# A change to a kernel

A Trainium2 kernel in raw Bass. Each change is traced through the code before it is run; then its result is given, and at the end why.

## The inputs

From the reference program:

~~~python
D_MODEL = 2048
BATCH = 1
SEQ = 256
DEPTH = 1
DA_HEADS = 4
DA_HD = 64
DA_W = DA_HEADS * 2 * DA_HD
SW_HEADS = 8
SW_KV = 2
SW_HD = 64
WINDOW = 128
SW_QW = SW_HEADS * SW_HD
SW_KW = SW_KV * SW_HD
MB_HEADS = 8
MB_HD = 64
MB_W = MB_HEADS * MB_HD
MB_BLOCK = 256
MB_TOPK = 3
MB_CHUNK = 32
Q_BLOCK = 128
N_BUCKETS = 32
MAX_DIST = 128
N_ATT_HEADS = DA_HEADS + SW_HEADS + MB_HEADS
N_BRANCH = 3
IN_W = 3 * DA_W + SW_QW + 2 * SW_KW + 3 * MB_W + N_BRANCH * D_MODEL
D_FF = 5632
CONV_W = 3
EPS = 1e-6
DEPTH_2 = 2
N_MIXERS = 2
GRID_W = 64
N_META = 16
NORM_EPS = 1e-6
ATTN_HEADS = 16
ATTN_KV_HEADS = 8
ATTN_GROUP = ATTN_HEADS // ATTN_KV_HEADS
ATTN_HEAD_DIM = 128
ATTN_WIDTH = ATTN_HEADS * ATTN_HEAD_DIM
ATTN_KV_WIDTH = ATTN_KV_HEADS * ATTN_HEAD_DIM
ATTN_IN = 2 * ATTN_WIDTH + 2 * ATTN_KV_WIDTH
ROPE_THETA = 10000.0
ROPE_AXIS_DIM = ATTN_HEAD_DIM // 2
GLA_HEADS = 4
GLA_KEY_DIM = D_MODEL // 2
GLA_VALUE_DIM = D_MODEL
GLA_HEAD_K = GLA_KEY_DIM // GLA_HEADS
def setup_inputs(seed=0):
    out = dict(first_inputs(seed))
    for name, value in second_inputs(seed + 1).items():
        if name != "x":
            out[name + "_2"] = value
    return out
def setup_inputs(seed=0):
    import zlib
    import numpy as np
    out = dict(_drawn_inputs(seed))
    spreads = {}
    factors = {'sinks': 4.641,
     'post_ffn_g': 3.465,
     'post_norm_2': 3.469,
     'attn_q_norm_2': 8.0,
     'attn_k_norm_2': 8.0,
     'gla_gk_bias_2': 2.671,
     'gla_o_norm_2': 6.124}
    for name, (base, spread) in spreads.items():
        noise = np.random.default_rng([zlib.crc32(name.encode()), seed]).standard_normal(out[name].shape)
        drawn = base * np.exp(spread * noise) if base else spread * noise
        out[name] = __import__('jax').numpy.asarray(drawn.astype(out[name].dtype))
    for name, factor in factors.items():
        out[name] = (out[name] * factor).astype(out[name].dtype)
    return out
~~~

## The kernel

This version passes the check below. Parts that the changes do not touch are left out, as marked.

~~~python
import math
from contextlib import ExitStack
import numpy as np
import concourse.bass as bass
from concourse import mybir
F32 = mybir.dt.float32
F32R = mybir.dt.float32r
ALU = mybir.AluOpType
ACT = mybir.ActivationFunctionType
AX = mybir.AxisListType
P = 128
D = 2048
KD = D // P
TB = 256
TM = 16
T2 = TB + TM
# ... lines 17 to 29 left out
AT_HEADS, AT_KV, AT_HD = 16, 8, 128
# ... lines 31 to 94 left out
def two_blocks_kernel(nc, A, out):
    ctx = ExitStack()
    with ctx:
        place_at = [(nc.sbuf_base + 31) // 32 * 32]
        def sb(name, shape, dt=F32, at_=None):
            size = int(np.prod(shape[1:])) * 4
            off = place_at[0] if at_ is None else at_
            t = nc.alloc_sbuf_tensor_at(name, shape, dt, offset=off)
            if at_ is None:
                place_at[0] = off + (size + 31) // 32 * 32
            return t
# ... lines 106 to 126 left out
        msq_at = place_at[0]
# ... lines 128 to 134 left out
        hm = sb("hm", [P, KD, TM], at_=tmp_at + KD * TM * 4)
        mstat = sb("mstat", [P, 2, TM], at_=tmp_at + 2 * KD * TM * 4)
        xpart = sb("xpart", [P, 2, 3, 4], at_=tmp_at + 3 * T2 * 4)
        xterm = sb("xterm", [P, 2, 3], at_=tmp_at + 3 * T2 * 4 + 96)
        R2 = place_at[0] + (128 - place_at[0]) % 256
        LIMIT = nc.sbuf_usable_end
        def region(*parts, base=None):
            off, made = R2 if base is None else base, []
            for name, shape, dt in parts:
                made.append(sb(name, shape, dt, at_=off))
                off += (int(np.prod(shape[1:])) * 4 + 31) // 32 * 32
            assert off <= LIMIT, (parts[0][0], off, LIMIT)
            return made
        def in_turns(ap):
            return ap.rearrange("p (h c) -> p c h", h=2)
        def halves(ap):
            return ap.rearrange("p (h c) -> p h c", h=2)
        def untwined(ap):
            return ap.rearrange("p (c h) -> p h c", h=2)
        def halves_of(ap):
            return ap.rearrange("p k (h c) -> p k h c", h=2)
        def untwined_of(ap):
            return ap.rearrange("p k (c h) -> p k h c", h=2)
        def parts_in_turns(ap):
            return ap.rearrange("p s (h c) -> p s c h", h=2)
        def parts_together(ap):
            return ap.rearrange("p (s c h) -> p h c s", s=2, h=2)
        def ha(t, k, c0, n):
            return t[:, k * AS + c0:k * AS + c0 + n]
        bias_at = R2 + 4 * (8 * TB * 2 + 4 * QKV + 4 * TB + 2 * TB + 2 * P)
        xn = sb("xn", [P, 2, D], at_=R2)
        mrow, prow, tabx, hots, line, lamv, xsum, xrstd = region(
            ("mrow", [TM, D], F32), ("prow", [P, PAR_GROUPS, P], F32),
            ("tabx", [N_BUCKETS + 1, N_HEADS], F32), ("hots", [N_BUCKETS + 1, 2, LINE], F32),
            ("line", [N_HEADS, 2, LINE], F32), ("lamv", [HD, 6], F32),
            ("xsum", [P, 2], F32), ("xrstd", [P, 2], F32), base=bias_at + N_HEADS * TB * 4)
        (qaT, kaT, vatok, qbT, kbT, vbtok, qcT, kcT, vctok, bias, yhi, ylo, sbias, prob, probT, osb, sinkb, sinkn, nmax, ssum,
         esink) = region(
            ("qaT", [P, 4, TB], F32), ("kaT", [P, 4, TB], F32), ("vatok", [P, 2, QKV], F32),
            ("qbT", [P, 4, TB], F32), ("kbT", [P, 2, TB], F32), ("vbtok", [P, 2, P], F32),
            ("qcT", [P, 4, TB], F32), ("kcT", [P, 4, TB], F32), ("vctok", [P, 2, QKV], F32),
            ("bias", [P, N_HEADS, TB], F32), ("yhi", [P, 12, TB], F32R), ("ylo", [P, 12, TB], F32R),
            ("sbias", [P, 2, 384], F32), ("prob", [P, 4, 384], F32), ("probT", [P, 2, 384], F32),
            ("osb", [P, 4, TB], F32), ("sinkb", [P, SW_HEADS], F32), ("sinkn", [P, SW_HEADS], F32), ("nmax", [P, 24, 2], F32),
            ("ssum", [P, 24, 2], F32), ("esink", [P, 8, 2], F32))
        osq = sb("osq", [P, 4, TB], F32, at_=bias_at)
        ors = sb("ors", [P, 4, TB], F32, at_=bias_at + 4096)
        yn = sb("yn", [P, 4, TB], F32, at_=bias_at + 8192)
        (gate,) = region(("gate", [P, 48, TB], F32))
        assert R2 + 48 * TB * 4 <= bias_at + N_HEADS * TB * 4
        mixtmp = sb("mixtmp", [P, 2, 4, TB], F32, at_=bias_at + N_HEADS * TB * 4 + 24 * TB * 4)
        YN_AT = [None, R2, act_at, R2 + 4 * KD * T2]
        GAIN_AT = [None, R2 + 4 * 2 * D, act_at + 4 * KD * AS, R2 + 4 * (KD * T2 + 2 * D)]
        XN_AT = [R2, R2 + 4 * 3 * D, R2 + 4 * (24 * T2 + 3 * 1024), R2 + 4 * (16 * T2 + 3 * D)]
        yn1, yn3 = (sb(f"yn{b}", [P, 2, D], at_=YN_AT[b]) for b in (1, 3))
        gain1, gain3 = (sb(f"gain{b}", [P, D], at_=GAIN_AT[b]) for b in (1, 3))
        yn2 = sb("yn2", [P, KD, AS], at_=YN_AT[2])
        gain2 = sb("gain2", [P, KD, AS], at_=GAIN_AT[2])
        xnorm = [xn] + [sb(f"xn{b}", [P, 2, D], at_=XN_AT[b]) for b in (1, 2, 3)]
        (yT,) = region(("yT", [P, KD, T2], F32))
        ghi, glo, pr = region(("ghi", [P, FT, TB], F32R), ("glo", [P, FT, TB], F32R), ("pr", [P, 2, TB], F32),
                              base=R2 + 64)
        cv = sb("cv", [P, 4, TB], F32, at_=tmp_at)
        rxdiag, rxrow = msq, rstd
        FIRST_GATED = 4
        qk2, v2, v2m, gs2, cos, sin, turned2, sq2, rs2, n2, nc2, nm2, sum2, vt2, pT3, z2_pad, z2hi_first, z2lo_first = region(
            ("qk2", [P, 24, T2], F32), ("v2", [P, 2, 1024], F32R), ("v2m", [P, 1024], F32R), ("gs2", [P, KD, T2], F32), ("cos", [P, T2], F32),
            ("sin", [P, T2], F32), ("turned2", [P, 2, T2], F32), ("sq2", [P, 2, T2], F32), ("rs2", [P, 2, T2], F32),
            ("n2", [P, 2, T2], F32), ("nc2", [P, 2, T2], F32), ("nm2", [P, AT_HEADS, 3], F32), ("sum2", [P, AT_HEADS, 3], F32), ("vt2", [P, 2, 4, T2], F32),
            ("pT3", [P, 2, T2], F32R), ("z2_pad", [P, 32 + 1216 - 2 * T2], F32), ("z2hi_first", [P, FIRST_GATED, AS], F32R), ("z2lo_first", [P, FIRST_GATED, AS], F32R))
        p2 = sb("p2", [P, 2, 3, T2], F32, at_=R2 + 4 * (24 * T2 + 3 * 1024 + KD * T2))
# ... lines 206 to 212 stand in the diff
                  [sb("v2_low10", [P, 512], F32R, at_=vt2_at + 4 * 512), sb("v2_low11", [P, 512], F32R, at_=vt2_at + 4 * 4 * T2)]]
        (gqk, v3, v3m, gg, maskf, maskb, reset, vt3, qdec, kinv, kendf, kendb, kfar, kback, sc, osq3, scm) = region(
            ("gqk", [P, 16, T2], F32), ("v3", [P, 2, D], F32), ("v3m", [P, D], F32R), ("gg", [P, KD, TB], F32), ("maskf", [P, P], F32),
            ("maskb", [P, P], F32), ("reset", [P, T2], F32), ("vt3", [P, 2, 4, T2], F32), ("qdec", [P, 2, 2, TB], F32),
            ("kinv", [P, 2, 2, TB], F32), ("kendf", [P, 2, T2], F32), ("kendb", [P, 2, TB], F32), ("kfar", [P, 2, 240], F32),
            ("kback", [P, 2, 192], F32), ("sc", [P, 2, TB], F32), ("osq3", [P, 4, TB], F32), ("scm", [P, TB], F32R))
        dec = sb("dec", [P, 2, 2, 4], F32, at_=tmp_at + 2 * T2 * 4)
        gate_at = R2 + 4 * (16 * T2 + 3 * D + KD * TB + 2 * P + T2 + 2 * 4 * T2)
        lrT = sb("lrT", [P, T2], F32R, at_=gate_at)
        up_at = R2 + 4 * (16 * T2 + 3 * D)
        up_w = sb("up_w", [2 * GL_RANK, 2, KT * P], F32, at_=up_at)
        up_parts = sb("up_parts", [P, 2, KT * P], F32R, at_=up_at + 4 * 2 * KT * P)
        zabs = sb("zabs", [P, 2, 4, T2], F32, at_=gate_at + 2 * T2 * 4 + 2 * KT * P * 4)
        z0_at = R2 + 4 * (16 * T2 + 3 * D + KD * TB + 2 * P + T2) + 192
        z0hi = sb("z0hi", [P, 4, TB], F32R, at_=z0_at)
        z0lo = sb("z0lo", [P, 4, TB], F32R, at_=z0_at + 4 * 4 * TB)
        yrow = sb("yrow", [P, 2, D], F32, at_=R2)
        orow = sb("orow", [P, 2, D], F32, at_=R2 + KD * T2 * 4)
        gainrow = sb("gainrow", [P, D], F32, at_=R2 + KD * T2 * 4 + 4 * 2 * D)
        ysum = sb("ysum", [P, 2, 4], F32, at_=tmp_at)
        yroot = sb("yroot", [P, 2], F32, at_=tmp_at + 32)
        bank = ctx.enter_context(nc.psum_tensor("bank", [P, 8, 512], F32))
        def rows_of(w, c0, width, k0, nk):
            return w.rearrange("(k p) n -> p k n", p=P)[:, k0:k0 + nk, bass.ds(c0, width)]
        w_in, w_out, w_up, w_down = A["w_in"][0], A["w_out"][0], A["w_up"][0], A["w_down"][0]
        w_o = [A["w_oa"][0], A["w_ob"][0], A["w_oc"][0]]
        attn_in, attn_out = A["attn_w_in_2"][0], A["attn_w_out_2"][0]
        gla_in, gla_out = A["gla_w_in_2"][0], A["gla_w_out_2"][0]
        lines_dram = nc.dram_tensor("bias_lines", [N_HEADS, LINE + 1], F32, kind="Internal").ap()
        park_dram = nc.dram_tensor("parked_x", [P, 2 * D], F32, kind="Internal").ap()
        def unit_tiles(ph, j):
            if ph == "kvb":
                return 4 * j, 4
            if ph == "oabc":
                return (2 * (j % 2), 2) if j % 8 < 4 else (j % 8 - 4, 1)
            if ph == "down":
                return (2 * (j % 24), 2) if j % 24 < 20 else (20 + j % 24, 1)
            if ph == "up":
                return 4 * (j % 8 // 2), 4
            if ph == "lr":
                return 0, KD
            return 2 * (j % 8), 2
        def chunk_of(ph, j):
            if ph == "kvb":
                return 0, j == 0, j == 3
            if ph == "oabc":
                return 3 * (j // 8) + min(j % 8 // 2, 2), j % 8 in (0, 2, 4), j % 8 in (1, 3, 7)
            if ph == "down":
                return j // 24, j % 24 == 0, j % 24 == 23
            if ph == "lr":
                return 0, True, True
            return j // 8, j % 8 == 0, j % 8 == 7
        def unit_width(u, i, n):
            if isinstance(i, int):
                u += i * n
                for ph in ("oabc", "down", "lr"):
                    if U0[ph] <= u < U0[ph] + TRIPS[ph] * UNITS[ph] and unit_tiles(ph, (u - U0[ph]) % UNITS[ph])[1] != 2:
                        return UNIT // 2
            return UNIT
        def is_rank_unit(u, i, n):
            return isinstance(i, int) and u + i * n == U0["lr"]
        def rank_columns(u, part):
            return whi[:, u % RING, :].rearrange("p (k s n) -> p k s n", k=KD, s=2)[:, :, part, :]
        def rank_rows(u):
            return raw[:, u % RAW, 0:UNIT // 2].rearrange("p (k n) -> p k n", k=KD)
        def unit_source(ph, i, j):
            k0, nk = unit_tiles(ph, j)
            def col(c, per):
                return at(c, i, per)
            if ph in ("qkva", "qkvc"):
                first = 0 if ph == "qkva" else 3 * QKV + QKV + 2 * P
# ... lines 284 to 329 left out
        qk_sq, qk_sum, qk_root, qk_rstd, qk_normed, qk_cos, qk_sin, qk_done = map(
            sem, "qk_sq qk_sum qk_root qk_rstd qk_normed qk_cos qk_sin qk_done".split())
# ... lines 332 to 335 left out
        x_parked, x_back, up_clear, z_sum, z_abs, z_min, z_exp, z_ln, z_sub, cum_ready, v3_turned, v3_taken = map(
            sem, "x_parked x_back up_clear z_sum z_abs z_min z_exp z_ln z_sub cum_ready v3_turned v3_taken".split())
# ... lines 338 to 343 left out
        for name, tiles in (("norm0", KD), ("mix", KD), ("norm1", KD), ("ff", FT), ("norm2", KD), ("z2", AT_HEADS),
# ... lines 345 to 366 left out
        def spare_rows(b, n):
            rows = bank[:, 4 + n, :] if b == 2 else xnorm[3][:, n // 2, 512 * (n % 2):512 * (n % 2) + 512]
            return rows.rearrange("p (k f) -> p k f", f=P)
# ... lines 370 to 410 left out
        def parts_of(s):
            h, second = divmod(s, 2)
            if h >= AT_HEADS:
                return ()
            return ((2,) if h % 2 == 0 else ()) if second else (0, 1)
        def parts_rows(q):
            return (P, P, 2 * TM)[q]
        def probs(h, q):
            return p2[0:parts_rows(q), (h // 2 if q == 2 else h) % 2, q, :]
# ... lines 420 to 435 left out
        def load_parameters(eng, first):
            for name, rows in PARAMS:
# ... lines 438 to 440 left out
                while r < rows:
                    g, p0 = divmod(PAR[name] + r, P)
                    m = min(rows - r, P - p0)
# ... lines 444 to 513 left out
        def _(act):
# ... lines 515 to 598 left out
            def rows_moments(b, c):
                for tt in range(2):
# ... lines 601 to 604 left out
                    for q, rows in ((0, x_rows(tt, 512 * c, 512)), (2, y_rows(b, tt, 512 * c, 512))):
                        act.wait_ge(xs_squared, N_XS[b] + 4 * c + 2 * tt + q // 2)
                        act.activation(spare_rows(b, 0), rows, ACT.Square, accum_out=xpart[:, tt, q, c:c + 1]).then_inc(xs_squared, 1)
# ... lines 608 to 826 left out
            def qk_norm(i, j):
                p, late = divmod(j, 2)
                if not late:
# ... lines 830 to 832 left out
                    act.activation(sq2[:, p % 2:p % 2 + 1, :], qk2[:, bass.ds(i * 4 + (p - 4), 1), :], ACT.Square)\
# ... lines 834 to 840 left out
            qk_out = feature_out(qk2, T2, ACT.Copy)
# ... lines 842 to 850 left out
            def values(s):
                for n, step in enumerate(VALUE_STEPS):
                    if s == step:
# ... lines 854 to 857 left out
                        else:
                            act.wait_ge(up_clear, 1)
                            act.activation(v2m[0:TM, i * 512:(i + 1) * 512], bank[0:TM, 7, :], ACT.Copy)
                            act.activation(v2m[32:32 + TM, i * 512:(i + 1) * 512], bank[0:TM, 7, :], ACT.Copy).then_inc(v2_taken, 1)
            def attend(s):
                h, second = divmod(s, 2)
                for q in parts_of(s):
                    rows = parts_rows(q)
# ... lines 866 to 868 left out
                    act.activation(probs(h, q), bank[0:rows, (4, 5, 4)[q], 0:T2], ACT.Exp,
                                   bias=nm2[0:rows, h, q:q + 1], accum_out=sum2[0:rows, h, q:q + 1]).then_inc(p2_ready, 1)
                if second and 1 <= h <= AT_HEADS:
# ... lines 872 to 882 left out
                    act.wait_ge(up_clear, 1)
# ... lines 884 to 888 left out
            def gated_hi(h):
                act.wait_ge(z2_ready, h + 1)
                act.activation(z2_part(0, h), qk2[:, h, :], ACT.Copy).then_inc(z2hi, 1)
# ... lines 892 to 919 left out
            def beside_gqk(i, j):
# ... lines 921 to 925 left out
                if j == 2:
                    act.wait_ge(up_clear, 2)
# ... lines 928 to 1059 left out
        def _(dve):
# ... lines 1061 to 1120 left out
            def start_step(i, j):
# ... lines 1122 to 1131 left out
                if j == 8:
# ... lines 1133 to 1136 left out
                    dve.tensor_scalar(qkgain[:, 0:AT_HEADS], column("attn_q_norm_2").to_broadcast([P, AT_HEADS]),
                                      AT_HD ** -0.5, None, ALU.mult).then_inc(lam_ready, 1)
                    dve.tensor_scalar(qkgain[:, AT_HEADS:], column("attn_k_norm_2").to_broadcast([P, AT_KV]), 1.0, None,
# ... lines 1140 to 1142 left out
            def rows_gained(b, c, tt):
# ... lines 1144 to 1146 left out
                rows, made, gain = bank[:, row_bank(b, c, tt), :], y_rows(b, tt, 512 * c, 512), gain_rows(b, 512 * c, 512)
                if b == 3:
                    y = dve.tensor_tensor(made, rows.rearrange("p (k f) -> p k f", f=P), gain, ALU.mult)
                else:
                    by_half = "p (h k) f -> p h k f"
                    y = dve.tensor_tensor(made.rearrange(by_half, h=2), rows.rearrange("p (k f h) -> p h k f", h=2, f=P),
# ... lines 1153 to 1488 left out
            def qk_norm(i, j):
# ... lines 1490 to 1500 left out
                dve.scalar_tensor_tensor(n2[:, p % 2:p % 2 + 1, :], qk2[:, bass.ds(i * 4 + (p - 4), 1), :],
                                         qkgain[:, bass.ds(i * 4 + (p - 4), 1)], rs2[:, p % 2:p % 2 + 1, :],
                                         ALU.mult, ALU.mult).then_inc(qk_normed, 1)
            def qk_rotate(p, i):
                head = qk2[:, bass.ds(i * 4 + (p - 4), 1), :]
                dve.wait_ge(qk_turned[p % 2], at(64 * (p // 2 - 1), i, 128))
                dve.tensor_tensor(head, turned2[:, p % 2:p % 2 + 1, :], sin[:, :].rearrange("p (o t) -> p o t", o=1),
                                  ALU.mult).then_inc(qk_sin, 1)
                dve.wait_ge(qk_sin, at(p - 3, i, 4))
                dve.wait_ge(qk_cos, at(p - 3, i, 4))
                dve.tensor_tensor(head, head, nc2[:, p % 2:p % 2 + 1, :], ALU.add).then_inc(qk_done, 1)
            def gated(h):
                dve.wait_ge(acc_free, 4 * C0["ag"] + h + 1)
                dve.wait_ge(o2_taken, h + 1)
                dve.tensor_tensor(qk2[:, h, :], qk2[:, h, :], gs2[:, h, :], ALU.mult).then_inc(z2_ready, 1)
            def attend(s):
                h, second = divmod(s, 2)
                for q in parts_of(s):
                    rows = parts_rows(q)
                    dve.wait_ge(s2_ready, part_number(h, q) + 1)
                    dve.tensor_reduce(nm2[0:rows, h, q:q + 1], bank[0:rows, (4, 5, 4)[q], 0:T2], AX.X, ALU.max, negate=True)\
                       .then_inc(max2_ready, 1)
                if not second and 2 <= h < AT_HEADS + 2:
                    hh = h - 2
                    dve.wait_ge(o2_ready, hh + 1)
                    dve.tensor_copy(halves(qk2[:, hh, :]), untwined(bank[:, 7, 0:T2])).then_inc(o2_taken, 1)
                if second and 1 <= h <= AT_HEADS:
                    hh = h - 1
                    dve.wait_ge(pT2_act, pT2_copies(hh - 1) + 1 if hh else 1)
                    if hh >= 2:
                        dve.wait_ge(o2_ready, hh - 1)
                    dve.tensor_tensor(pT2_low[hh % 2][:, :, 0:TB], bank[:, 6, :].rearrange("p (k t) -> p k t", k=2),
                                      pT2[:, hh % 2, 0:2, 0:TB].bitcast(F32), ALU.subtract).then_inc(pT2_dve, 1)
                if second and h < AT_HEADS:
                    dve.wait_ge(p2_ready, part_number(h + 1, 0))
                    dve.reciprocal(sum2[:, h, 0:2], sum2[:, h, 0:2]).then_inc(inv2, 1)
                    if h % 2 == 0:
                        dve.reciprocal(sum2[0:2 * TM, h, 2:3], sum2[0:2 * TM, h, 2:3]).then_inc(inv2, 1)
                    dve.wait_ge(inv2, meta_turns(h))
                    for q in range(3 if h % 2 == 0 else 2):
                        dve.tensor_scalar(probs(h, q), probs(h, q), sum2[0:parts_rows(q), h, q:q + 1], None,
                                          ALU.mult).then_inc(p2_scaled, 1)
                if second and 1 <= h <= AT_HEADS:
                    hh = h - 1
                    dve.wait_ge(pT2_act, pT2_copies(hh))
                    if hh % 2 == 0:
                        if hh:
                            dve.wait_ge(o2_ready, hh)
                        turned_meta = bank[:, 5, 0:4 * TM].rearrange("p (k h t) -> p k h t", k=2, h=2)
                        for odd in range(2):
                            dve.tensor_tensor(pT2_low[odd][:, :, TB:T2], turned_meta[:, :, odd, :],
                                              pT2[:, odd, 0:2, TB:T2].bitcast(F32), ALU.subtract)
                    dve.tensor_tensor(pT3[32:32 + TM, hh % 2, :], bank[0:TM, 5, 4 * TM:4 * TM + T2],
                                      pT3[0:TM, hh % 2, :].bitcast(F32), ALU.subtract).then_inc(pT_low, 1)
                for n, step in enumerate(VALUE_STEPS):
                    if s != step:
                        continue
                    i, tt = VALUE_TILES[n]
                    dve.wait_ge(v2_taken, n + 1)
                    if tt < 2:
                        dve.tensor_tensor(v2_low[i][tt][:, :], bank[:, 7, :], v2[:, tt, i * 512:(i + 1) * 512].bitcast(F32),
                                          ALU.subtract).then_inc(v_low, 1)
                        continue
                    dve.tensor_tensor(v2m[64:64 + TM, i * 512:(i + 1) * 512], bank[0:TM, 7, :],
                                      v2m[0:TM, i * 512:(i + 1) * 512].bitcast(F32), ALU.subtract).then_inc(v_low, 1)
                if second and s >= 17:
                    gated((s - 17) // 2)
            trip("aqk", 0, after=later_lo(2))
            dve.wait_ge(const_in, 32)
            trip("aqk", 1, after=qk_norm)
            with dve.Fori(2, TRIPS["aqk"]) as i:
                trip("aqk", i, after=qk_norm)
            trip("av", 0, after=lambda i, j: qk_norm(TRIPS["aqk"], j))
            def rotated(i, j):
                if j >= 2:
                    attend(j - 2)
                if j != 1:
# ... lines 1578 to 1584 stand in the diff
            for h in range(11, AT_HEADS):
                gated(h)
            def gated_low(h):
                if h == FIRST_GATED:
                    dve.wait_ge(act_ready, LO["z2"] + FIRST_GATED)
                dve.wait_ge(z2hi, h + 1)
                dve.tensor_tensor(z2_part(1, h), qk2[:, h, :], z2_part(0, h).bitcast(F32), ALU.subtract).then_inc(act_ready, 1)
            def before_aout(i, j):
                if (i, j) == (0, 0):
                    for h in range(FIRST_GATED, 8):
                        gated_low(h)
            def beside_aout(i, j):
                if i == 0 and j < 2:
                    for h in range(8 + 4 * j, 12 + 4 * j):
                        gated_low(h)
                if i and j == 3:
                    for tt in range(2):
                        rows_gained(3, i - 1, tt)
                if i and j == 4:
                    rows_crossed(3, i - 1)
                if i == TRIPS["aout"] - 1 and j == 6:
                    row_coefficients(3)
            for i in range(TRIPS["aout"]):
                trip("aout", i, None, before_aout, beside_aout, held=int(i == TRIPS["aout"] - 1))
            norm(3, "gqk")
            def beside_gqk(i, j):
                if j == 0:
                    meta_sum(1)
                if j == 3:
                    meta_inverse(1)
                    y = yT[:, :, TB:T2]
                    dve.tensor_tensor(y, y, over_meta(mstat[:, 1, :]), ALU.mult).then_inc(m_scaled, 1)
                    dve.wait_ge(m_scaled, 2)
                    dve.tensor_tensor(y, y, over_columns(G_POST_META), ALU.mult).then_inc(m_scaled, 1)
                    dve.wait_ge(m_scaled, 3)
                    dve.tensor_tensor(xm[:, :, :], xm[:, :, :], y, ALU.add).then_inc(m_made, 1)
                if j == 4:
                    meta_sum(2)
                if j == 6:
                    meta_norm(2, 3)
                    meta_lo(2)
            trip("gqk", 0, after=later_lo(3))
            trip("gqk", 1, after=beside_gqk)
            R = 2 * GL_RANK
            def up_low(i, j):
                if (i, j) == (2, 4):
                    dve.wait_ge(up_hi, 1)
                    dve.tensor_tensor(up_parts[R:2 * R, :, :], up_w[:, :, :], up_parts[0:R, :, :].bitcast(F32), ALU.subtract)\
                       .then_inc(up_lo, 1)
            for i in range(2, TRIPS["gqk"]):
                trip("gqk", i, after=up_low)
            def lr_out(i, chunk, u, n):
                dve.wait_ge(up_hi, 2)
                dve.tensor_tensor(halves(lrT[2 * R:3 * R, :]), untwined(bank[0:R, 7, 0:T2]), halves(lrT[0:R, :].bitcast(F32)), ALU.subtract)\
                   .then_inc(acc_free, 4)
            stream("lr", lr_out)
            def log_decay(g, j):
                if g == 0 and j == 0:
                    dve.wait_ge(x_parked, 16)
                    dve.wait_ge(const_in, 112)
                if j == 0:
                    for t in range(4):
                        n = 4 * g + t
                        dve.wait_ge(z_abs, n + 1)
                        dve.tensor_scalar(halves(cum[:, n, :]), untwined(bank[:, 4 + t, 0:T2]), column("gla_gk_bias_2", n), 0.0, ALU.add,
                                          ALU.min).then_inc(z_min, 1)
                if j == 3:
                    dve.wait_ge(z_ln, g + 1)
                    dve.wait_ge(z_min, 4 * g + 4)
                    dve.tensor_tensor(cum[:, 4 * g:4 * g + 4, :], cum[:, 4 * g:4 * g + 4, :], zabs[:, g % 2, :, :], ALU.subtract)\
# ... lines 1655 to 1700 left out
            def blocks(ap, p0, p1, c0, step, width):
                rows = ap[p0:p1, :]
                return bass.AP(tensor=rows.tensor, offset=rows.offset + c0, ap=[list(rows.ap[0]), [step, 2], [1, width]])
# ... lines 1704 to 1795 left out
        def _(pe):
# ... lines 1797 to 2049 left out
                    mm.then_inc(tile_pass, (1, 2)[tt])
            qkv("qkvc")
            for i in range(2):
                for j in range(UNITS["gates"]):
                    features("gates", i, j, model(TB), TB, both=model_parts)
                    beside("gates", i, j)
            with pe.Fori(2, TRIPS["gates"]) as i:
                for j in range(UNITS["gates"]):
                    features("gates", i, j, model(TB), TB, both=model_parts)
            pe.wait_ge(o_free, 12)
            pe.wait_ge(y_done, 1)
            for i in range(TRIPS["oabc"]):
                for j in range(UNITS["oabc"]):
                    branch = chunk_of("oabc", j)[0] % 3
                    features("oabc", i, j, lambda part, k: (yhi, ylo)[part][:, 4 * branch + k, :], TB)
            for i in range(TRIPS["wout"]):
                for j in range(UNITS["wout"]):
                    rows_of_unit("wout", 1, i, j)
                    if (i, j) == (0, 10):
                        meta_mean(0)
            keep_busy(1, 12)
            for g in range(2):
                norm_turn(1, g)
            def spread_rows():
                pe.wait_ge(rx_diag, 2)
                for tt in range(2):
                    mm = pe.matmul(bank[:, 7, tt * P:(tt + 1) * P], ones[:, :], rxdiag[:, tt * P:(tt + 1) * P], start=True, stop=True)
                mm.then_inc(rx_spread, 1)
            for j in range(UNITS["up"]):
                if j == 9:
                    pe.wait_ge(rx_row, 1)
                features("up", 0, j, model(TB), TB, LO["norm1"] if j < 8 else None, both=model_parts)
                if j in (0, 2, 3):
                    g = 2 * j if j > 1 else 2
                    norm_turn(1, g)
                    norm_turn(1, g + 1)
                if j == 7:
                    spread_rows()
            with pe.Fori(1, TRIPS["up"]) as i:
                for j in range(UNITS["up"]):
                    features("up", i, j, model(TB), TB, both=model_parts)
            for i in range(TRIPS["down"]):
                for j in range(UNITS["down"]):
                    rows_of_unit("down", 2, i, j)
            norm(2)
            pe.wait_ge(m_ready, 1)
            def qk_norm(i, j):
                p, odd = divmod(j, 2)
                if odd:
                    return
                pe.wait_ge(qk_sq, at(p - 3, i, 4))
                if not under(p - 4, i, 4, 2):
                    pe.wait_ge(qk_root, at(p - 5, i, 4))
                pe.matmul(bank[:, 4 + p % 2, 0:T2], ones[:, :], sq2[:, p % 2, :], start=True, stop=True).then_inc(qk_sum, 1)
            TOK = ((0, P), (P, P), (TB, TM))
            def turn_values(src, b, tt):
                c0, rows = TOK[tt]
                for t in range(4):
                    mm = pe.transpose(bank[0:rows, b, t * P:(t + 1) * P], src[:, t, c0:c0 + rows], ident[:, :])
                return mm
            def attend(s):
                h, second = divmod(s, 2)
                for q in parts_of(s):
                    c0, rows = TOK[q]
                    if s == 0 and q == 0:
                        pe.wait_ge(qk_done, 24)
                    if q == 0 and h:
                        pe.wait_ge(p2_ready, part_number(h, 0))
                    if q == 1 and h >= 2:
                        pe.wait_ge(pT2_act, pT2_copies(h - 2))
                        pe.wait_ge(pT_low, h - 1)
# ... lines 2121 to 2128 stand in the diff
                    pe.wait_ge(p2_scaled, part_number(hh + 1, 0))
                    if hh:
                        pe.wait_ge(pT2_dve, hh)
                    for kt in range(2):
                        for q in range(2):
                            mm = pe.transpose(bank[:, 6, kt * TB + q * P:kt * TB + (q + 1) * P],
                                              p2[:, hh % 2, q, kt * P:(kt + 1) * P], ident[:, :])
                    mm.then_inc(p2_turned, 1)
                    if h < AT_HEADS:
                        pe.wait_ge(p2_ready, part_number(h, 2))
                    if hh % 2 == 0:
                        for kt in range(2):
                            pe.transpose(bank[:, 5, 2 * kt * TM:2 * (kt + 1) * TM], probs(hh, 2)[:, kt * P:(kt + 1) * P],
                                         ident[0:2 * TM, 0:2 * TM])
                    c0 = 4 * TM + TB - hh % 2 * TM
                    pe.transpose(bank[0:TM, 5, c0:c0 + 2 * TM], probs(hh, 2)[:, TB:T2], ident[0:2 * TM, 0:2 * TM])
                    for q in range(2):
                        mm = pe.transpose(bank[0:TM, 5, 4 * TM + q * P:4 * TM + (q + 1) * P], probs(hh, q)[:, TB:T2], ident[:, :])
                    mm.then_inc(p2_turned, 1)
                if not second and 2 <= h < AT_HEADS + 2:
                    hh = h - 2
                    kv = hh // 2
                    pe.wait_ge(pT2_act, pT2_copies(hh))
                    pe.wait_ge(pT2_dve, hh + 1)
                    pe.wait_ge(pT_low, hh + 1)
                    pe.wait_ge(v2_taken, 3 * (1 + kv // 4))
                    pe.wait_ge(v2_taken, sum(step < s for step in VALUE_STEPS))
                    pe.wait_ge(v_low, sum(step < s for step in VALUE_STEPS))
                    if hh:
                        pe.wait_ge(o2_taken, hh)
                    for kt in range(2):
                        values_of = (v2[:, kt, kv * P:(kv + 1) * P], v2_low[kv // 4][kt][:, kv % 4 * P:(kv % 4 + 1) * P])
                        turned_of = (pT2[:, hh % 2, kt, :], pT2_low[hh % 2][:, kt, :])
                        for vp, tp in PASSES:
                            pe.matmul(bank[:, 7, 0:T2], values_of[vp], in_turns(turned_of[tp]), start=(kt, vp, tp) == (0, 0, 0), stop=False)
                    pe.matmul(bank[:, 7, 0:T2], v2m[0:64 + TM, kv * P:(kv + 1) * P], in_turns(pT3[0:64 + TM, hh % 2, :]),
                              start=False, stop=True).then_inc(o2_ready, 1)
                for n, step in enumerate(VALUE_STEPS):
                    if s == step:
                        i, tt = VALUE_TILES[n]
                        if n % 3 == 0:
                            pe.wait_ge(acc_free, 4 * (C0["av"] + i + 1))
                        if s > 4:
                            pe.wait_ge(o2_taken, (s - 1) // 2 - 1)
                        if n:
                            pe.wait_ge(v2_taken, n)
                            pe.wait_ge(v_low, n)
                        turn_values(vt2[:, i, :, :], 7, tt).then_inc(v2_turned, 1)
            def aqk_trip(i, norms=True):
                for j in range(UNITS["aqk"]):
                    features("aqk", i, j, model(T2), T2, None if norms else LO["norm2"])
                    if norms:
                        qk_norm(i, j)
                    elif j < 6:
                        norm_turn(2, 2 + j)
            aqk_trip(0, norms=False)
            aqk_trip(1)
            with pe.Fori(2, TRIPS["aqk"]) as i:
                aqk_trip(i)
            for i in range(TRIPS["av"]):
                for j in range(UNITS["av"]):
                    features("av", i, j, model(T2), T2)
                    if i == 0:
                        qk_norm(TRIPS["aqk"], j)
                    elif j >= 2:
                        attend(j - 2)
            for i in range(TRIPS["ag"]):
                for j in range(UNITS["ag"]):
                    features("ag", i, j, model(T2), T2)
                    attend(8 * (i + 1) + j - 2)
            def turn_y(c, t):
# ... lines 2200 to 2301 left out
                score(bank[C:P, 5, 3 * C:4 * C], kback, 0, 1, 1)
                for tt in range(2):
                    score(bank[0:C, 5, (4 + tt) * C:(5 + tt) * C], kendf, 2 * tt * C, 0, 2 * tt + 1)
                    mm = score(bank[C:P, 5, (4 + tt) * C:(5 + tt) * C], kendb, (2 * tt + 1) * C, 1, 2 * tt)
                mm.then_inc(x_sum, 1)
            def head_step(h, lag):
                if lag == 0:
                    scores(h)
                if lag == 1:
                    far_scores(h)
                if lag == 3:
                    pe.wait_ge(v3_taken, 3 * TRIPS["gv"])
                    pe.wait_ge(sc_ready, 3 * h + 3)
                    pe.wait_ge(scm_low, h + 1)
                    pe.wait_ge(v_low, 6 + GL_HEADS)
                    for v in range(4):
                        col = h * GL_V + v * P
                        o = bank[:, 6 + v // 2, (v % 2) * TB:(v % 2 + 1) * TB]
                        for k in range(2):
                            pe.matmul(o, v3[:, k, col:col + P], sc[:, k, :], start=k == 0, stop=False)
                        mm = pe.matmul(o, v3m[0:64 + TM, col:col + P], scm[0:64 + TM, :], start=False, stop=True)
                    mm.then_inc(o3_ready, 1)
                if lag == 4:
                    pe.wait_ge(sc_part, 2 * h + 2)
                    pe.wait_ge(o3_added, 2 * h + 2)
                    pe.matmul(bank[:, 4, 0:TB], ones[:, :], osq3[:, 0, :], start=True, stop=True).then_inc(o3_sum, 1)
            for i in range(TRIPS["gg"]):
                for j in range(UNITS["gg"]):
                    features("gg", i, j, model(TB), TB)
                    if (i, j) == (0, 0):
                        for tt in range(3):
                            values(TRIPS["gv"] - 1, tt)
                    for h in range(GL_HEADS):
                        head_step(h, 8 * i + j - HEAD_AT[h])
            def gout_half(i, j, tt):
                u, (_, begins, ends) = U0["gout"] + i * UNITS["gout"] + j, chunk_of("gout", j)
                n = 2 * i + j // 8
                k0, nk = unit_tiles("gout", j)
                w = [t[:, u % RING, :].rearrange("p (k n) -> p k n", k=nk) for t in (whi, wlo)]
                b = 2 * (n % 2) + tt
                if begins and n < 2:
                    pe.wait_ge(acc_free, 4 * (C0["gout"] - 1) + b + 1)
                elif begins:
                    pe.wait_ge(y_gained, 8 + 2 * (n - 2) + tt + 1)
                if n == 0:
                    pe.wait_ge(act_ready, LO["z3"] + j // 2 + 1)
                for k in range(nk):
                    for wp, ap in PASSES:
                        mm = pe.matmul(bank[:, b, :], gated(ap, k0 + k)[:, tt * P:(tt + 1) * P], in_turns(w[wp][:, k, :]),
                                       start=begins and k == 0 and (wp, ap) == (0, 0),
                                       stop=ends and k == nk - 1 and wp == 1)
                mm.then_inc(tile_pass, 2)
            last = UNITS["gout"] - HELD_UNITS
            for i in range(TRIPS["gout"]):
                for j in range(UNITS["gout"]):
                    unit_begin("gout", i, j)
                    gout_half(i, j, 0)
                    if i == 0 or j < last:
                        gout_half(i, j, 1)
            for j in range(last, UNITS["gout"]):
                gout_half(TRIPS["gout"] - 1, j, 1)
        @block.gpsimd
        def _(pool):
            def low(dst, whole, high, done):
                pool.tensor_tensor(dst, whole, high.bitcast(F32), ALU.subtract).then_inc(done, 1)
            pool.wait_ge(ya_hi, 1)
            low(ylo[:, 0:DA_HEADS, :], yn[:, :, :], yhi[:, 0:DA_HEADS, :], y_done)
            with pool.Fori(0, TRIPS["up"]) as i:
                for t in range(4):
                    pool.wait_ge(ff_prod, at(t + 1, i, 4))
                    pool.tensor_copy(ghi[:, bass.ds(i * 4 + t, 1), :], pr[:, t % 2:t % 2 + 1, :]).then_inc(ffhi_ready, 1)
                    pool.wait_ge(ffhi_ready, at(t + 1, i, 4))
                    low(glo[:, bass.ds(i * 4 + t, 1), :], pr[:, t % 2:t % 2 + 1, :], ghi[:, bass.ds(i * 4 + t, 1), :], act_ready)
            pool.wait_ge(const_in, 32)
            pool.memset(v2m[0:64 + TM, :].bitcast(F32), 0.0)
            pool.memset(pT3[0:64 + TM, :, :].bitcast(F32), 0.0).then_inc(up_clear, 1)
            for n in range(24):
                pool.wait_ge(qk_normed, n + 1)
                if n >= 2:
                    pool.wait_ge(qk_done, n - 1)
                pool.tensor_tensor(nc2[:, n % 2, :], n2[:, n % 2, :], cos[:, :], ALU.mult).then_inc(qk_cos, 1)
            for h in range(FIRST_GATED):
                pool.wait_ge(z2hi, h + 1)
                low(z2_part(1, h), qk2[:, h, :], z2_part(0, h), act_ready)
            pool.wait_ge(y_gained, 8)
            pool.memset(v3m[0:64 + TM, :].bitcast(F32), 0.0)
            pool.memset(scm[0:64 + TM, :].bitcast(F32), 0.0)
            pool.wait_ge(xn_turned, 4 * KD // 2)
            pool.memset(up_w[:, :, :], 0.0).then_inc(up_clear, 1)
            for h in range(GL_HEADS):
                keys = gqk[:, KT + 2 * h:KT + 2 * h + 2, :]
                for d, (t, T) in enumerate(((kendf, T2), (kendb, TB))):
                    pool.wait_ge(e_d, 2 * h + d + 1)
                    pool.tensor_tensor(t[:, :, :], t[:, :, :], keys[:, :, 0:T], ALU.mult).then_inc(k_end, 1)
                for d in range(2):
                    pool.wait_ge(e_k, 2 * h + d + 1)
                    pool.tensor_tensor(kinv[:, d, :, :], kinv[:, d, :, :], keys[:, :, 0:TB], ALU.mult).then_inc(k_inv, 1)
                if h == 1:
                    pool.wait_ge(z3hi, 1)
                    low(z0lo[:, :, :], gg[:, 0:4, :], z0hi[:, :, :], act_ready)
            for h in range(1, GL_HEADS):
                pool.wait_ge(z3hi, h + 1)
                tiles = [t[:, :].rearrange("p (k t) -> p k t", t=AS)[:, 4 * h:4 * h + 4, 0:TB] for t in (alo, ahi)]
                if h == 1:
                    pool.wait_ge(tile_pass, 4 * U0["gout"])
                low(tiles[0], gg[:, 4 * h:4 * h + 4, :], tiles[1], act_ready)
INS = ["x", "rel_bias_table", "w_in", "b_gate", "lam_q1", "lam_k1", "lam_q2", "lam_k2", "diff_subln_g", "sinks", "w_oa",
       "w_ob", "w_oc", "w_out", "pre_mix_g", "post_mix_g", "pre_ffn_g", "post_ffn_g", "w_up", "conv_w", "conv_b", "w_down",
       "meta_tokens_2", "pre_norm_2", "post_norm_2", "attn_w_in_2", "attn_q_norm_2", "attn_k_norm_2", "attn_w_out_2",
       "gla_w_in_2", "gla_gk_up_2", "gla_gk_bias_2", "gla_o_norm_2", "gla_w_out_2"]
def kernel(**inputs):
    import concourse.bacc as bacc
    from concourse.bass_utils import run_bass_kernel_spmd
    nc = bacc.Bacc("TRN2", target_bir_lowering=False, num_devices=1, dynamic_dma_scratch_size=64)
    arrays = {name: np.ascontiguousarray(inputs[name]) for name in INS}
    arrays |= shape_constants()
    access = {name: nc.dram_tensor(f"in_{name}", a.shape, mybir.dt.from_np(a.dtype), kind="ExternalInput").ap()
              for name, a in arrays.items()}
    access["subln"] = access["diff_subln_g"]
    out = nc.dram_tensor("out", (TB, D), F32, kind="ExternalOutput").ap()
    two_blocks_kernel(nc, access, out)
    result = run_bass_kernel_spmd(nc, [{f"in_{name}": a for name, a in arrays.items()}], core_ids=[0])
    return result.results[0]["out"].reshape(1, TB, D)
~~~

## The check

Each version is built for the chip and then run in the instruction-level simulator with its race detector on. The run must end, and the outputs must be finite and agree with the reference within bounds. A version can fail by a data race, a semaphore race, a deadlock, NaN or inf, wrong values, a read of memory that it has not written, or a refusal by the build. The simulator fills memory that was never written with NaN and refuses most reads of bytes that still belong to an earlier tile.

## Change 1, to the kernel above

~~~diff
--- before.py
+++ after.py
@@ -206,7 +206,7 @@
         pT2 = sb("pT2", [P, 2, 2, T2], F32R, at_=R2 + 4 * (24 * T2 + 3 * 1024 + KD * T2 + 6 * T2))
         pT2_low = [sb("pT2_low0", [P, 2, T2], F32R, at_=R2 + 4 * (24 * T2 + 3 * 1024 + KD * T2 + 10 * T2)),
                    sb("pT2_low1", [P, 2, T2], F32R, at_=tmp_at)]
-        qmeta = sb("qmeta", [P, AT_HEADS * TM], F32, at_=msq_at)
+        qmeta = sb("qmeta", [P, AT_HEADS * TM + P - 2 * TM], F32, at_=msq_at)
         vt2_at = R2 + 4 * (24 * T2 + 3 * 1024 + KD * T2 + 12 * T2 + 2 * 3 * AT_HEADS)
         pad_at = vt2_at + 4 * (2 * 4 * T2 + 2 * T2)
         v2_low = [[sb("v2_low00", [P, 512], F32R, at_=pad_at), sb("v2_low01", [P, 512], F32R, at_=vt2_at)],
@@ -1578,7 +1578,7 @@
                     return
                 qk_rotate(3, TRIPS["aqk"])
                 dve.wait_ge(qk_done, 24)
-                dve.tensor_copy(qmeta[:, :].rearrange("p (h t) -> p h t", t=TM), qk2[:, 0:AT_HEADS, TB:T2]).then_inc(qk_done, 1)
+                dve.tensor_copy(qmeta[:, 0:AT_HEADS * TM].rearrange("p (h t) -> p h t", t=TM), qk2[:, 0:AT_HEADS, TB:T2]).then_inc(qk_done, 1)
             trip("av", 1, after=rotated)
             for i in range(TRIPS["ag"]):
                 trip("ag", i, after=lambda i, j: attend(8 * (i + 1) + j - 2))
@@ -2121,8 +2121,8 @@
                     if q == 2:
                         pe.wait_ge(p2_ready, part_number(h, 1))
                         pe.wait_ge(qk_done, 25)
-                    queries = qk2[:, h, c0:c0 + rows] if q < 2 else qmeta[:, h * TM:(h + 2) * TM]
-                    pe.matmul(bank[0:parts_rows(q), (4, 5, 4)[q], 0:T2], queries, qk2[:, AT_HEADS + h // 2, :],
+                    queries = qk2[:, h, c0:c0 + rows] if q < 2 else qmeta[:, h * TM:h * TM + P]
+                    pe.matmul(bank[:, (4, 5, 4)[q], 0:T2], queries, qk2[:, AT_HEADS + h // 2, :],
                               start=True, stop=True).then_inc(s2_ready, 1)
                 if second and 1 <= h <= AT_HEADS:
                     hh = h - 1
~~~

### Trace

1. The diff, hunk by hunk.
 - Hunk 1: `qmeta` at `msq_at` grows from `AT_HEADS * TM` = 256 to 256 + 128 - 32 = 352 fp32 columns, or 1024 to 1408 bytes per partition.
 - Hunk 2: the DVE copy into `qmeta` is restricted to `qmeta[:, 0:AT_HEADS * TM]`, columns 0 to 255, and still increments `qk_done`.
 - Hunk 3: for part q = 2 the stationary operand becomes `qmeta[:, h * TM:h * TM + P]`, 128 columns instead of 32. Every score matmul's output becomes `bank[:, (4, 5, 4)[q], 0:T2]`, all 128 partitions. `s2_ready` increments are unchanged.

2. Shapes. For q = 0 and q = 1, `parts_rows` is 128, so `bank[:, ...]` names the same output as before. For q = 2 the output has 128 partitions and the operand 128 columns, so M matches. N is 272 fp32, or 1088 bytes, within one 2 KiB bank. The operand is fp32 in SBUF like the `qk2` side. Legal for TensorE. The largest h with q = 2 is 14, so the slice ends at 14*16 + 128 = 352, exactly the new width and in bounds.

3. Does the taller output in bank 4 trample anything? Partitions 32 to 127 of bank 4 last held part (h, 0). Before q = 2 the PE executes `pe.wait_ge(p2_ready, part_number(h, 1))`, which follows the Exp of (h, 0); that Exp reads the bank after the DVE maximum. Both readers are done by then. The next writer of bank 4, part (h+1, 0), waits `pe.wait_ge(p2_ready, part_number(h, 0))` with its own h, so the Exp of the meta part precedes it. The extra rows raise no bank conflict in the printed lines.

4. Does a garbage row reach a result? The stationary column m makes only output partition m. The readers use `bank[0:rows, ...]` with rows = `2 * TM` = 32: the reduce with `nm2[0:rows...]`, and the Exp likewise. Output rows 0 to 31 come from columns h*16 to h*16+31, which are exactly the old operand. The extra rows are dropped, so values in use do not change. The PSUM page says a `first_mm` matmul overwrites and sets its bits; each of these is a single `start=True, stop=True` matmul, so nothing accumulates.

5. Who fills the columns now read? The only printed write is the copy to columns 0 to 255, after `dve.wait_ge(qk_done, 24)`; the PE waits `pe.wait_ge(qk_done, 25)`. By hand, with h even and second = 1:
 - h = 0 (s = 1): columns 0 to 127, all written.
 - h = 8 (s = 17): columns 128 to 255, all written, just fitting.
 - h = 10 (s = 21): columns 160 to 287; 256 to 287 are outside the copy.
 - h = 12: 192 to 319, with 64 beyond.
 - h = 14 (s = 29): 224 to 351, with 96 beyond.

6. Is there another writer for columns 256 to 351 under the name `qmeta`? The pool's clearing memsets before `up_clear` cover `v2m[0:64 + TM, :]` and `pT3[0:64 + TM, :, :]` only. No printed line clears the tail of `qmeta`. The narrowed destination in hunk 2 confirms that the copy leaves it alone.

7. Could older contents count as a write? `rxdiag, rxrow = msq, rstd`, and `rxdiag` is read as two 128-column pieces, so 256 columns at `msq` are used earlier. What lies at `msq_at + 1024` is set in lines 128 to 134, which are left out. Either those 384 bytes were never written, which leaves NaN, or they carry another tensor's data. Both are refused on a read through `qmeta`: the check rejects unwritten memory and bytes still belonging to an earlier tile. That the resulting rows are unused does not help, since the refusal is at the operand read.

8. Could the tail meet a live buffer? `pT2_low1` stands at `tmp_at` and is written during `attend`; if `tmp_at` fell within 384 bytes of the old end, the tail would overlap it too. The addresses are in lines left out, so this stays open and is only possible. No space sum is needed: `place_at` does not move for a tensor given `at_`.

9. Weighing. Bank 4 reuse, semaphore counts and used values all hold. The tail of `qmeta` is read at h = 10, 12 and 14 on every schedule and has no printed writer under that name. The forecast is a refused read of unwritten or stale bytes, first at the meta matmul of h = 10. An overlap race with a neighbour is less likely; a pass would need the older bytes to be accepted as written.

Verdict before the run: it reads memory that it has not written, or goes out of bounds (chance of passing: 20 in 100).

### Result

The version read memory that it had not written, or went out of bounds.

~~~text
RuntimeError: Attempt to read data for sbuf tensor qmeta_142 (id: 99) accessed memory that's potentially conflicting with
  - rstd_62 (line 102, 
~~~

## Trying a fix

Steps 5 and 7 hold: `qmeta_142` is read past its copied 256 columns from h = 10, where some of the bytes belong to `rstd_62`, whose location reads line 102. The cut message names no head. Heads 10, 12 and 14 need written, owned columns.

~~~diff
--- before.py
+++ after.py
@@ -207,7 +207,8 @@
         pT2_low = [sb("pT2_low0", [P, 2, T2], F32R, at_=R2 + 4 * (24 * T2 + 3 * 1024 + KD * T2 + 10 * T2)),
                    sb("pT2_low1", [P, 2, T2], F32R, at_=tmp_at)]
-        qmeta = sb("qmeta", [P, AT_HEADS * TM + P - 2 * TM], F32, at_=msq_at)
+        qmeta = sb("qmeta", [P, AT_HEADS * TM], F32, at_=msq_at)
         vt2_at = R2 + 4 * (24 * T2 + 3 * 1024 + KD * T2 + 12 * T2 + 2 * 3 * AT_HEADS)
         pad_at = vt2_at + 4 * (2 * 4 * T2 + 2 * T2)
+        qmeta_high = sb("qmeta_high", [P, 6 * TM + P - 2 * TM], F32, at_=pad_at + 4 * 512)
         v2_low = [[sb("v2_low00", [P, 512], F32R, at_=pad_at), sb("v2_low01", [P, 512], F32R, at_=vt2_at)],
                   [sb("v2_low10", [P, 512], F32R, at_=vt2_at + 4 * 512), sb("v2_low11", [P, 512], F32R, at_=vt2_at + 4 * 4 * T2)]]
@@ -1579,4 +1580,6 @@
                 qk_rotate(3, TRIPS["aqk"])
                 dve.wait_ge(qk_done, 24)
+                dve.tensor_copy(qmeta_high[:, 0:6 * TM].rearrange("p (h t) -> p h t", t=TM), qk2[:, 10:AT_HEADS, TB:T2])
+                dve.tensor_copy(qmeta_high[:, 6 * TM:6 * TM + P - 2 * TM], qk2[:, 0, 0:P - 2 * TM])
                 dve.tensor_copy(qmeta[:, 0:AT_HEADS * TM].rearrange("p (h t) -> p h t", t=TM), qk2[:, 0:AT_HEADS, TB:T2]).then_inc(qk_done, 1)
             trip("av", 1, after=rotated)
@@ -2122,5 +2125,6 @@
                         pe.wait_ge(p2_ready, part_number(h, 1))
                         pe.wait_ge(qk_done, 25)
-                    queries = qk2[:, h, c0:c0 + rows] if q < 2 else qmeta[:, h * TM:h * TM + P]
+                    meta_of, first = (qmeta, h) if h < 10 else (qmeta_high, h - 10)
+                    queries = qk2[:, h, c0:c0 + rows] if q < 2 else meta_of[:, first * TM:first * TM + P]
                     pe.matmul(bank[:, (4, 5, 4)[q], 0:T2], queries, qk2[:, AT_HEADS + h // 2, :],
                               start=True, stop=True).then_inc(s2_ready, 1)
~~~

Every slice stays 128 columns wide: `qmeta` ends at 256 for h = 8, and `qmeta_high` ends at 192 for h = 14. Those 192 columns fill the rest of the 704-column `z2_pad` after the 512 of `v2_low00`. The final copy still brings `qk_done` to 25 after the two new ones. The remaining risk is an unprinted user of the pad; nothing printed uses its last 192 columns during `attend`, so a pass is likely. Chance of passing: 85 in 100.

The patched version passed the check.

The run confirms that the patch passes the check; the patched version was not run on a chip. It cures the fault: the operand and output stay 128 wide, and each operand column has a writer. It gives up the single 352-column `qmeta`, adds two copies and takes 192 columns of `z2_pad`. That left-out lines leave them alone was assumed; the check found no conflict.

## Why change 1 failed

The rule comes from the check: most reads of bytes that were never written, or that still belong to an earlier tile, are refused, this matmul operand's among them, even where the result is discarded. Before the change the widest reach was h = 14 with 32 columns, which ends at column 256, exactly where the copy ends.

On a chip, likely only the checker objects: per the Trainium skill's TensorE page the matmul is `lhsT.T @ rhs`, so a stray stationary column feeds only its own output row, and the reduce and Exp read `bank[0:rows, ...]` with 32 rows. Whether another engine still writes those bytes then rests on lines left out; not run.

The trace in hindsight. The forecast was right. Step 5 decided it, with step 6 finding no writer for the tail. Step 7 left open whether the 384 tail bytes were unwritten or another tensor's, because the lines placing `rstd` are left out; the message settles that at least some of them are `rstd`'s. Step 8's possible overlap with `tmp_at` also rested on left-out lines and stays open: the patched version returns `qmeta` to 256 columns, so its run does not test the wider tensor at `msq_at`.

To carry over. When an operand is padded to a wider slice so that extra rows are merely discarded, evaluate the slice's end at the last index and find a write of those padding columns under that tensor's name, ordered before the read, especially where the tensor is laid over older ones.
